# A change to a kernel

A Trainium2 kernel in Tile. Each change is traced through the code before it is run; then its result is given, and at the end why.

## The inputs

From the reference program:

~~~python
D_MODEL = 1024
BATCH = 1
SEQ = 256
DEPTH = 2
GRID_W = 64
CTX_LEN = 256
WIN_H = 8
WIN_W = 16
HD_A = 64
H_A = D_MODEL // 2 // HD_A
H_B = 4
DV_B = D_MODEL // 2 // H_B
DK_B = DV_B // 2
MLSTM_CHUNK = 64
HD_C = 128
H_C = D_MODEL // HD_C
KV_C = max(H_C // 4, 1)
Q_BLOCK = 128
ROPE_THETA = 10000.0
N_EXPERTS = 16
N_GROUPS = 4
EXP_PER_GROUP = N_EXPERTS // N_GROUPS
TOP_K = 2
D_FF_EXPERT = D_MODEL // 2
N_EVEN = (DEPTH + 1) // 2
N_ODD = DEPTH // 2
D_MIX = H_A * HD_A + H_B * DV_B
SIZES_EVEN = (H_A * HD_A, H_A * HD_A, H_A * HD_A,
              H_B * DK_B, H_B * DK_B, H_B * DV_B, H_B * DV_B, 4 * H_B)
D_IN_EVEN = sum(SIZES_EVEN)
SIZES_ODD = (H_C * HD_C, KV_C * HD_C, KV_C * HD_C)
D_IN_ODD = sum(SIZES_ODD)
EPS = 1e-6
NEG_BIG = -1e30
kernel_name = "hybrid_natten_mlstm_gqa_moe_prefix"
_drawn_inputs = setup_inputs
def setup_inputs(seed: int = 0) -> dict:
    key = jax.random.key(seed)
    ks = jax.random.split(key, 32)
    D = D_MODEL
    def nrm(k, shape, scale):
        return jax.random.normal(k, shape, jnp.float32) * scale
    i_b = nrm(ks[13], (N_EVEN, 2, H_B), 0.1)
    f_b = 3.0 + 3.0 * jax.random.uniform(ks[14], (N_EVEN, 2, H_B), jnp.float32)
    mlstm_gate_b = jnp.stack([i_b[:, 0], f_b[:, 0], i_b[:, 1], f_b[:, 1]], axis=1).reshape(N_EVEN, 4 * H_B)
    return {
        "x": nrm(ks[0], (BATCH, SEQ, D), 1.0),
        "c": nrm(ks[1], (BATCH, D), 1.0),
        "ctx": nrm(ks[2], (BATCH, CTX_LEN, D), 1.0),
        "c_ctx": nrm(ks[3], (D,), 1.0),
        "ada_w": nrm(ks[4], (DEPTH, D, 6 * D), 0.5 * D ** -0.5),
        "ada_b": nrm(ks[5], (DEPTH, 6 * D), 0.02),
        "norm_mix_g": 1.0 + nrm(ks[6], (DEPTH, D), 0.05),
        "norm_ffn_g": 1.0 + nrm(ks[7], (DEPTH, D), 0.05),
        "even_w_in": nrm(ks[8], (N_EVEN, D, D_IN_EVEN), D ** -0.5),
        "even_w_out": nrm(ks[9], (N_EVEN, D_MIX, D), D_MIX ** -0.5),
        "na_q_norm_g": 1.0 + nrm(ks[10], (N_EVEN, HD_A), 0.05),
        "na_k_norm_g": 1.0 + nrm(ks[11], (N_EVEN, HD_A), 0.05),
        "na_rpb": nrm(ks[12], (N_EVEN, H_A, 2 * WIN_H - 1, 2 * WIN_W - 1), 0.02),
        "mlstm_gate_b": mlstm_gate_b,
        "mlstm_norm_g": 1.0 + nrm(ks[15], (N_EVEN, H_B * DV_B), 0.05),
        "odd_w_in": nrm(ks[16], (N_ODD, D, D_IN_ODD), D ** -0.5),
        "odd_w_out": nrm(ks[17], (N_ODD, H_C * HD_C, D), (H_C * HD_C) ** -0.5),
        "gqa_q_norm_g": 1.0 + nrm(ks[18], (N_ODD, HD_C), 0.05),
        "gqa_k_norm_g": 1.0 + nrm(ks[19], (N_ODD, HD_C), 0.05),
        "router_w": nrm(ks[20], (D, N_EXPERTS), D ** -0.5),
        "router_b": nrm(ks[21], (N_EXPERTS,), 0.01),
        "exp_w1": nrm(ks[22], (DEPTH, N_EXPERTS, D, D_FF_EXPERT), D ** -0.5),
        "exp_w3": nrm(ks[23], (DEPTH, N_EXPERTS, D, D_FF_EXPERT), D ** -0.5),
        "exp_w2": nrm(ks[24], (DEPTH, N_EXPERTS, D_FF_EXPERT, D), D_FF_EXPERT ** -0.5),
    }
def setup_inputs(seed=0):
    import zlib
    import numpy as np
    out = dict(_drawn_inputs(seed))
    spreads = {}
    factors = {'na_q_norm_g': 8.0,
     'na_k_norm_g': 8.0,
     'na_rpb': 31.159,
     'mlstm_norm_g': 3.077,
     'gqa_q_norm_g': 8.0,
     'gqa_k_norm_g': 8.0}
    for name, (base, spread) in spreads.items():
        noise = np.random.default_rng([zlib.crc32(name.encode()), seed]).standard_normal(out[name].shape)
        drawn = base * np.exp(spread * noise) if base else spread * noise
        out[name] = __import__('jax').numpy.asarray(drawn.astype(out[name].dtype))
    for name, factor in factors.items():
        out[name] = (out[name] * factor).astype(out[name].dtype)
    return out
~~~

## The kernel

This version passes the check below. Parts that the changes do not touch are left out, as marked.

~~~python
import math
from contextlib import ExitStack
import concourse.bass as bass
import concourse.tile as tile
from concourse import mybir
F32 = mybir.dt.float32
F32R = mybir.dt.float32r
I32 = mybir.dt.int32
AF = mybir.ActivationFunctionType
OP = mybir.AluOpType
AX = mybir.AxisListType
PSUM = bass.MemoryType.PSUM
DRAM = bass.MemoryType.DRAM
P = 128
D = 1024
J = D // P
L = 256
S = 256
T = L + S
# ... lines 20 to 22 left out
H_C, HD_C, KV_C = 8, 128, 2
NE = 16
F = 512
EPS = 1e-6
NEG = -1e30
CAP, HALF = 128, 64
# ... lines 29 to 75 left out
def _model(tc, nc, ctx, A, out, dbg):
    V, SC, PE, GP, SY = nc.vector, nc.scalar, nc.tensor, nc.gpsimd, nc.sync
# ... lines 78 to 84 left out
    def wt_(shape, tag, dt=F32):
        pool = cur["late"] if tag in cur.get("lt", ()) else cur["wk"]
        return pool.tile(shape, dt, tag=tag, name=tag, bufs=cur["wb"].get(tag, 1))
# ... lines 88 to 103 left out
    def wtile(src, a, c, pool=None, t=None):
# ... lines 105 to 127 left out
    slots = const.tile([P, P], F32, name="slots")
    GP.iota(slots, pattern=[[1, P]], base=0, channel_multiplier=0, allow_small_or_imprecise_dtypes=True)
# ... lines 130 to 132 left out
    V.tensor_scalar(ident, jp, 0.0, None, op0=OP.is_equal)
# ... lines 134 to 139 left out
    V.tensor_scalar(home, pidx, float(T), None, op0=OP.add)
# ... lines 141 to 144 left out
    V.tensor_scalar(tri, jp, 0.0, None, op0=OP.is_gt)
    maskf = const.tile([P, P], F32, name="maskf")
    V.tensor_scalar(maskf, jp, 0.0, NEG, op0=OP.is_lt, op1=OP.mult)
    maskb = const.tile([P, P], F32, name="maskb")
    V.tensor_scalar(maskb, jp, 0.0, NEG, op0=OP.is_gt, op1=OP.mult)
# ... lines 150 to 157 left out
        V.tensor_scalar(x, src, mul, EPS, op0=OP.mult, op1=OP.add)
# ... lines 159 to 178 left out
    def square_sum(quads, j, tag, held=None):
# ... lines 180 to 195 left out
        n, nb = T, NB
# ... lines 197 to 205 left out
    def ada_tiles(l, g, pool=None):
        src = A["ada_w"][l].rearrange("(j p) c -> p j c", p=P)
        for k in range(J):
            yield wtile(src[:, k:k + 1, g * 2048:(g + 1) * 2048], 1, 2048, pool)
    def ada_group(l, g, tag="ad", tiles=None):
# ... lines 211 to 217 left out
        for v in range(2):
            src = pt.rearrange("p jj (v h r) -> p v h jj r", v=2, h=2)[:, v, :, :, 0:2]
            dst = mod[l][:, 2 * g + v].rearrange("p (h jj) m -> p h jj m", h=2)
# ... lines 221 to 227 left out
    def splitw(w, eng=V):
        a, b = w.shape[1:] if len(w.shape) == 3 else (1, w.shape[1])
        both = []
# ... lines 231 to 233 left out
        hi, lo = both
        SC.copy(hi, w)
        eng.tensor_tensor(lo, w, hi.bitcast(F32), op=OP.subtract)
# ... lines 237 to 242 left out
    def moe_shift(l, lat0, pool, tag, B2):
# ... lines 244 to 258 left out
        lp = pt_([P, nm * J * NE], tag)
        PE.matmul(lp, lhsT=ones, rhs=prod, start=True, stop=True)
        V.tensor_reduce(lgb, lp.rearrange("p (m j e) -> p m e j", m=nm, j=J), axis=AX.X, op=OP.add)
        yield brow, lgb
    def moe_front(l, lat0, A2, pool):
        n0 = lat0 * L
        n, nm = T - n0, 2 - lat0
        nb = n // P
# ... lines 267 to 270 left out
        def step(j):
# ... lines 272 to 291 left out
        def finish(rt, put_row, brow, lgb, counts=None):
# ... lines 293 to 297 left out
            rs = rt.tile([P, nb], F32, name="rs")
            rsqrt(rs, tp[:, :, 0], 1.0 / D, [P, nb])
# ... lines 300 to 306 left out
            R = lambda name, k=NE: rt.tile([P, nb, k], F32, name=name)
            g4 = [P, nb, 4, 4]
            v4 = lambda t: t.rearrange("p b (g e) -> p b g e", g=4)
            score, sel, t0, t1 = R("score"), R("sel"), R("t0"), R("t1")
            for b in range(nb):
                V.scalar_tensor_tensor(t1[:, b, :], tp[:, b, 32:32 + NE], rs[:, b:b + 1], lgb[:, b * P // L, :],
# ... lines 313 to 317 left out
            V.tensor_tensor(sel, score, rb[:, None, :].to_broadcast([P, nb, NE]), op=OP.add)
            rank, gs, grank = R("rank"), R("gs", 4), R("grank", 4)
            msk, pos, wts = R("msk"), R("pos"), R("wts")
            def ranks(dst, src, x, name):
                d = rt.tile([P, x, 4, 4], F32, name="d" + name)
                s4 = [P, x, 4, 4]
                V.tensor_tensor(d, src[:, :, None, :].to_broadcast(s4), src[:, :, :, None].to_broadcast(s4), op=OP.subtract)
                V.tensor_tensor(d, d, below[:, None].to_broadcast(s4), op=OP.is_gt)
                V.tensor_reduce(dst, d, axis=AX.X, op=OP.add)
            m4 = lambda t: t.rearrange("p b (g e) -> p (b g) e", g=4)
            ranks(m4(rank), m4(sel), 4 * nb, "e")
            V.scalar_tensor_tensor(t0, rank, 2.0, sel, op0=OP.is_lt, op1=OP.mult)
            V.tensor_reduce(gs, v4(t0), axis=AX.X, op=OP.add)
# ... lines 331 to 333 left out
            V.scalar_tensor_tensor(v4(msk), v4(rank), 2.0, grank[:, :, :, None].to_broadcast(g4), op0=OP.is_lt, op1=OP.mult)
            mx = R("mx", 1)
            pp = pt_([P, nb, NE], "t")
            for c in range(nb - 1):
                PE.matmul(pp[:, c + 1:, :], lhsT=ones, rhs=msk[:, c:c + 1, :].to_broadcast([P, nb - 1 - c, NE]),
# ... lines 339 to 342 left out
            V.tensor_scalar(t0, msk, -1e6, 1e6, op0=OP.mult, op1=OP.add)
            V.tensor_tensor(t1, score, msk, op=OP.mult)
            V.tensor_reduce(mx, t1, axis=AX.X, op=OP.add)
            V.reciprocal(mx, mx)
            V.tensor_tensor(pos, pp, t0, op=OP.add)
            V.tensor_tensor(wts, t1, mx.to_broadcast([P, nb, NE]), op=OP.mult)
            rows_half(1)
            return pos, wts, msk
        return step, finish
# ... lines 352 to 361 stand in the diff
        V.tensor_tensor(perm, rank[:, None, :].to_broadcast(sq_), slots[:, 0:DYN, None].to_broadcast(sq_), op=OP.is_equal)
        V.tensor_tensor(ahead, perm, slots[:, None, FIX:NE].to_broadcast(sq_), op=OP.mult)
        V.tensor_reduce(byrank, ahead, axis=AX.X, op=OP.add)
# ... lines 365 to 379 stand in the diff
        V.tensor_reduce(lst[:, 0, :], le, axis=AX.X, op=OP.add)
        V.tensor_tensor(le, le, ext[:, None, :].to_broadcast(sq_), op=OP.mult)
        V.tensor_reduce(lst[:, 1, :], le, axis=AX.X, op=OP.add)
        V.tensor_tensor(lst[:, 2, :], slots[:, 0:NX], lst[:, 1, :], op=OP.subtract)
        V.tensor_tensor(le, slots[:, None, 0:NE].to_broadcast(sq_), lst[:, 0, :, None].to_broadcast(sq_), op=OP.is_equal)
        V.tensor_tensor(le, le, cap[:, None, :].to_broadcast(sq_), op=OP.mult)
# ... lines 386 to 393 stand in the diff
                A["exp_w2"][l].rearrange("e (p j) d -> e p j d", p=P))
    below = const.tile([P, 4, 4], F32, name="below")
    V.tensor_tensor(below, slots[:, None, 0:4].to_broadcast([P, 4, 4]), slots[:, 0:4, None].to_broadcast([P, 4, 4]), op=OP.is_lt)
    V.tensor_scalar(below, below, -1.2e-38, None, op0=OP.mult)
    BIG = 6
    BLOCKS = [(0,), (1,), (8, 9), (2,), (3,), (10, 11), (4,), (5,), (12, 13), (6,), (7,), (14, 15)]
    class Stream:
        def __init__(self):
            self.w, self.ctl, self.reg, self.loaded = experts(0), None, {}, {}
            up = lambda i: [(l, x, q) for x in range(2) for q in range(2) for l in BLOCKS[i]]
            down = lambda i: [(l, 2, q) for q in range(2) for l in BLOCKS[i]]
            self.todo = [k for i in range(FIX) for k in up(i)] + [k for i in range(FIX) for k in down(i)]
            for i in range(FIX, len(BLOCKS) + 1):
                self.todo += (up(i) if i < len(BLOCKS) else []) + (down(i - 1) if i > FIX else [])
        def load(self):
            l, x, q = self.todo.pop(0)
            w = self.w[x]
            if l < FIX:
                src = w[l]
            else:
                if l not in self.reg:
                    c = NX + 1 + l
                    self.reg[l] = nc.values_load(self.ctl[0:1, c:c + 1], engines=[mybir.EngineType.SP], min_val=0, max_val=NE - 1)
                src = w[bass.ds(self.reg[l], 1)].rearrange("o p j f -> p (o j) f")
            m = 4 if x < 2 else 2
            self.loaded[l, x, q] = wtile(src[:, m * q:m * q + m, :], m, 2048 // m)
        def take(self, *key):
            while key not in self.loaded:
                self.load()
            return self.loaded[key]
    def moe_rows(finish, shift, rows, yacc, fst, st, rt, ahead1, stream):
        yr = None
        n, nb = T, NB
        w1, w3, w2 = experts(0)
        halves = {}
        def put_row(b, i, tp, r, shift):
            if i == 0:
                halves[b] = wt_([P, D], "xg")
# ... lines 432 to 438 left out
        cn = pt_([P, NE], "pj")
        def counts(msk):
            for b in range(nb):
                PE.matmul(cn, lhsT=ones, rhs=msk[:, b, :], start=(b == 0), stop=(b == nb - 1))
        pos, wts, msk = finish(rt, put_row, *shift, counts)
# ... lines 444 to 451 left out
        aux = rt.tile([P, nb, NE, 4], F32R, name="aux")
        lpos, lwts = rt.tile([P, nb, NE], F32, name="lpos"), rt.tile([P, nb, NE], F32, name="lwts")
        GP.memset(aux[:, :, :, 3].bitcast(F32), 0.0)
        def put_aux(aux, pos, wts):
            m = pos.shape[-1]
            SC.copy(aux[:, :, :, 1], wts)
            V.tensor_tensor(aux[:, :, :, 2], wts, aux[:, :, :, 1].bitcast(F32), op=OP.subtract)
            V.tensor_tensor(aux[:, :, :, 0], pcol[:, :, None].to_broadcast([P, nb, m]), pos, op=OP.subtract)
        put_aux(aux[:, :, 0:FIX], pos[:, :, 0:FIX], wts[:, :, 0:FIX])
# ... lines 461 to 478 left out
        ahead, source = [], parts()
        def part():
            while len(ahead) <= LOOK and None not in ahead:
                ahead.append(next(source, None))
            return ahead.pop(0)
        def one_hot(i):
            ls = BLOCKS[i]
            m = len(ls)
            src = (pos if i < FIX else lpos)[:, :, ls[0]:ls[0] + m, None]
            oh = wt_([P, nb, P], "oh", F32R)
            V.tensor_tensor(oh.rearrange("p b (l r) -> p b l r", l=m), slots[:, None, None, 0:P // m].to_broadcast([P, nb, m, P // m]),
                            src.to_broadcast([P, nb, m, P // m]), op=OP.is_equal)
            return oh
        def slot_rows(oh, auxcol, idx, we, m=1):
            tb = pt_([P, 4 * m], "ad")
            for b in range(nb):
                PE.matmul(tb, lhsT=oh[:, b], rhs=auxcol(b), start=(b == 0), stop=(b == nb - 1))
            for i in range(m):
                s = slice(P // m * i, P // m * (i + 1))
                V.tensor_scalar(idx[s], tb[s, 4 * i:4 * i + 1], home[s], None, op0=OP.add)
                V.tensor_reduce(we[s], tb[s, 4 * i + 1:4 * i + 3], axis=AX.X, op=OP.add)
            return tb
        def way_back(ohs, back):
            bp = pt_([P, T], "pj")
# ... lines 503 to 510 stand in the diff
        def scatter(ys, idx):
            GP.indirect_dma_start(out=yacc[:, :], out_offset=bass.IndirectOffsetOnAxis(ap=idx[:, :1], axis=0),
                                  in_=ys, in_offset=None, compute_op=OP.add)
        def table(i):
            l, m = BLOCKS[i][0], len(BLOCKS[i])
            IDX[i], WE[i] = wt_([P, 1], "idx", I32), wt_([P, 1], "we")
            oh = one_hot(i)
            tb = slot_rows(oh, lambda b: aux[:, b, l:l + m, :], IDX[i], WE[i], m)
            if m == 2:
                IDX2[i] = wt_([HALF, 1], "idx2", I32)
                V.tensor_tensor(IDX2[i], tb[HALF:, 4:5], home[HALF:], op=OP.add)
            if i:
                XG[i] = gather(IDX[i])
# ... lines 524 to 531 left out
        def x_turn(i):
            if is_small(i):
                XH[i] = wt_([P, J, P], "xh")
            else:
                XH[i], XL[i] = wt_([P, J, P], "xh", F32R), wt_([P, J, P], "xl", F32R)
# ... lines 537 to 541 left out
        def x_first(oh):
            XH[0], XL[0] = wt_([P, J, P], "xh", F32R), wt_([P, J, P], "xl", F32R)
            for h in range(2):
                xt = pt_([P, 4, P], "a")
                for j in range(4):
                    for b in range(nb):
                        PE.matmul(xt[:, j, :], lhsT=halves[b][:, (4 * h + j) * P:(4 * h + j + 1) * P], rhs=oh[:, b].bitcast(F32),
                                  start=(b == 0), stop=(b == nb - 1))
                if h == 0:
                    SC.activation(nothing, xt[:, 0, 0:1], AF.Silu)
                done = x_split(0, h, xt)
            return done
        def two_halves(out, lhsT, rhs, start, stop):
            with_last = PE.matmul(out[HALF:], lhsT=lhsT[:, HALF:], rhs=rhs[1], start=start, stop=stop)
            with tc.issue_after(with_last.ins):
                PE.matmul(out[0:HALF], lhsT=lhsT[:, 0:HALF], rhs=rhs[0], start=start, stop=stop)
        def up(i):
            H13[i] = []
            for x in range(2):
                h_ = pt_([P, F], "o")
# ... lines 562 to 570 left out
                for kk in range(4):
                    hi, lo = part()
                    for k in (2 * kk, 2 * kk + 1):
                        PE.matmul(h_, lhsT=XH[i][:, k, :], rhs=hi[:, k % 2, :], start=(k == 0), stop=False)
                        PE.matmul(h_, lhsT=XH[i][:, k, :], rhs=lo[:, k % 2, :], start=False, stop=False)
                        PE.matmul(h_, lhsT=XL[i][:, k, :], rhs=hi[:, k % 2, :], start=False, stop=(k == J - 1))
        def silu_product(ac, h1, h3):
            chunks = lambda t: t.rearrange("p (q k) -> p k q", k=4)
            a = ac.rearrange("p (k q) -> p k q", k=4)
            SC.activation(a, chunks(h1), AF.Silu)
            V.tensor_tensor(a, a, chunks(h3), op=OP.mult)
        def gated(i):
            AC[i] = wt_([P, F], "ac")
# ... lines 584 to 596 left out
        def down_(i):
# ... lines 598 to 600 left out
            for k in range(4):
                if is_small(i):
                    ws = [stream.take(l, 2, k // 2)[:, k % 2, :] for l in BLOCKS[i]]
                else:
                    hi, lo = part()
                for c in range(2):
# ... lines 607 to 610 left out
                    PE.matmul(yp[c], lhsT=AH[i][:, k, :], rhs=hi[:, s], start=(k == 0), stop=False)
                    PE.matmul(yp[c], lhsT=AH[i][:, k, :], rhs=lo[:, s], start=False, stop=False)
                    PE.matmul(yp[c], lhsT=AL[i][:, k, :], rhs=hi[:, s], start=False, stop=(k == 3))
                yield
            if i in DIR:
                Y[i] = wt_([P, D], "ys" if i < DIR[-1] else "xh", F32R), wt_([P, D], "xg", F32R)
# ... lines 617 to 620 left out
            elif is_small(i):
                ys = [wt_([P, D], "ys")[0:HALF] for _ in range(2)]
                for c in range(2):
                    s = slice(c * 512, (c + 1) * 512)
                    SC.activation(ys[0][:, s], yp[c][0:HALF], AF.Copy, scale=WE[i][0:HALF])
                    V.tensor_tensor(ys[1][:, s], yp[c][HALF:], WE[i][HALF:, 0:1].to_broadcast([HALF, 512]), op=OP.mult)
                scatter(ys[0], IDX[i][0:HALF])
                scatter(ys[1], IDX2[i])
            else:
                ys = wt_([P, D], "ys")
                for c in range(2):
                    SC.activation(ys[:, c * 512:(c + 1) * 512], yp[c], AF.Copy, scale=WE[i])
                scatter(ys, IDX[i])
            yield
        def residual0(j, ps):
            for m in range(2):
                s = slice(m * L, (m + 1) * L)
                V.scalar_tensor_tensor(XT[:, j, s], ps[:, s], mod[0][:, 5, j, m:m + 1], XT[:, j, s], op0=OP.mult, op1=OP.add)
        oh0 = table(0)
# ... lines 640 to 666 stand in the diff
            V.tensor_copy(px, pos[:, :, bass.ds(e, 1)].rearrange("p b o -> p (b o)"))
            V.tensor_scalar(px, px, off, None, op0=OP.subtract)
            wx = fb.tile([P, nb], F32, name="wx0")
            V.tensor_copy(wx, wts[:, :, bass.ds(e, 1)].rearrange("p b o -> p (b o)"))
            axx = fb.tile([P, nb, 1, 4], F32R, name="axx")
            V.memset(axx.bitcast(F32), 0.0)
            put_aux(axx, px[:, :, None], wx[:, :, None])
            idx, we = fb.tile([P, 1], I32, name="idxf"), fb.tile([P, 1], F32, name="wef")
# ... lines 675 to 684 stand in the diff
                    PE.transpose(xt[:, j, :], xg[:, (4 * i + j) * P:(4 * i + j + 1) * P], ident)
                V.tensor_copy(xs[:, 4 * i:4 * i + 4], xt)
            hh = []
            for wsrc in (w1, w3):
                src = wsrc[bass.ds(e, 1)].rearrange("o p j f -> p (o j) f")
# ... lines 690 to 696 stand in the diff
                        PE.matmul(h_, lhsT=xs[:, k, :], rhs=w[:, i, :], start=(k == 0), stop=(k == J - 1))
            ac = wt_([P, F], "ac")
            silu_product(ac, *hh)
            at = pt_([P, 4, P], "pj")
            for k in range(4):
                PE.transpose(at[:, k, :], ac[:, k * P:(k + 1) * P], ident)
            as_ = wt_([P, 4, P], "ah")
            V.tensor_copy(as_, at)
# ... lines 705 to 711 stand in the diff
                              start=(k == 0), stop=(k == 3))
            ys = wt_([P, D], "ys")
            SC.activation(ys[:, 0:512], yp[0], AF.Copy, scale=we)
            V.tensor_scalar(ys[:, 512:], yp[1], we, None, op0=OP.mult)
            for j in range(J):
                o = pt_([P, T], "a")
# ... lines 718 to 725 stand in the diff
            V.tensor_scalar(second, second.bitcast(F32), float(-HALF), None, op0=OP.add)
            for _ in range(PRE, LOOK + 1):
                ahead.append(next(source))
            for i in range(2, LEAD):
                table(i)
        n_ = len(BLOCKS)
        for i in range(n_ + 1):
            if i < n_:
# ... lines 734 to 736 left out
            if i == n_ - 1:
                backs = wt_([P, 2, T], "xg", F32R)
# ... lines 739 to 772 left out
        quads, held = pt_([P, T], "ad"), {}
        tags = ("a", "a", "o", "o", "pj", "t", "t", "a")
        for j0, j1 in ((0, 6), (6, 8)):
# ... lines 776 to 780 left out
            for j in range(j0, j1):
                sums(j)
                residual0(j, acc[j])
                square_sum(quads, j, "hi", held)
        return quads
    def moe_chip(finish, shift, fst, rt, rowp):
        n, nb = S, S // P
        w1, w3, w2 = experts(1)
        r_hi = rowp.tile([P, nb, D], F32R, name="r_hi")
        r_lo = rowp.tile([P, nb, D], F32R, name="r_lo")
        def put_row(b, i, tp, r, shift):
            t = wt_([P, F], "ac").rearrange("p (k q) -> p k q", k=J)
            hi, lo = halves_of(r_hi[:, b], i), halves_of(r_lo[:, b], i)
            V.scalar_tensor_tensor(t, tp, r, shift, op0=OP.mult, op1=OP.add)
            SC.copy(hi, t)
            GP.tensor_tensor(lo, t, hi.bitcast(F32), op=OP.subtract)
        cn = pt_([P, NE], "ad")
        def counts(msk):
            for b in range(nb):
                PE.matmul(cn, lhsT=ones, rhs=msk[:, b, :], start=(b == 0), stop=(b == nb - 1))
        pos, wts, msk = finish(rt, put_row, *shift, counts)
        fst.close()
        fb = fst.enter_context(tc.tile_pool(name="fb1", bufs=1, reuse_waits="tile"))
# ... lines 804 to 807 left out
        for t in acc:
            PE.matmul(t, lhsT=zero, rhs=zero[:, None, :].to_broadcast([P, 4, P]), start=True, stop=False, skip_group_check=True)
        QUART = HALF // 2
        MED = 5
        LAST = FIX + 1 + MED
        SMALL0 = LAST + 1
        LANES = SMALL0 + DYN - 1 - MED
        GROUPS = [(0, 1), (9, 10), (2, 3), (11, 12), (4, 5), (13, 14), (6, 7), (15, 16), (LAST,)]
        OH, X = {}, {}
        def pick(src, *parts):
            total = sum(len(ps) * width for ps, width in parts)
            ohs = wt_([P, nb, 4 * HALF], "oh", F32R)[:, :, 0:total]
            x = wt_([P, J, 4 * HALF], "x")[:, :, 0:total]
# ... lines 821 to 851 left out
        def up_small(h, xs, load):
            for half in range(2):
                ws = [[load(), load()] for _ in xs]
                for i in range(4):
                    k = 4 * half + i
                    side_by_side((h, 2 * c + e, xs[e][:, k, :], ws[e][c][:, i, :], k == 0, k == J - 1)
                                 for e in range(2) for c in range(2))
        def gated(h):
            ac = wt_([P, F], "ac")
            chunks = lambda t: t.rearrange("p (q k) -> p k q", k=4)
            a = ac[64:128].rearrange("p (k q) -> p k q", k=4)
            SC.activation(a, chunks(h[0:64]), AF.Silu)
            V.tensor_tensor(a, a, chunks(h[64:128]), op=OP.mult)
            return ac
        def a_turn(ac):
            at = pt_([P, 4, HALF], "ad")
            for k in range(4):
                PE.transpose(at[:, k, :], ac[64:128, k * P:(k + 1) * P], ident[64:128, 64:128])
            a = wt_([P, 4, HALF], "at")
# ... lines 871 to 874 left out
        def down_pair(both, load, shared):
            y = [pt_([P, 512], "o") for _ in range(2)]
            ws = {(q, i): load() for q in range(2) for i in range(2 - shared)}
            for q, c in [(q, c) for c in range(2) for q in range(2)]:
                ws.setdefault((q, 1), ws[q, 0])
                for k in (2 * q, 2 * q + 1):
                    for i, a in enumerate(both):
# ... lines 882 to 901 left out
        def weighted(ys, we):
            yh, yl = (wt_([P, D], t, F32R) for t in ("yh", "yl"))
            for c, y in enumerate(ys):
# ... lines 905 to 917 left out
        def pass_tiles():
            ex = {}
            def of(w, p):
                return w[p] if p < FIX else w[bass.ds(ex[p], 1)].rearrange("o p j f -> p (o j) f")
            for es in GROUPS:
                es = [e for e in es if e != FIX + 1]
                for e in es:
                    if e >= FIX:
                        c = nx + 1 + e
                        ex[e] = nc.values_load(ctl[0:1, c:c + 1], engines=[mybir.EngineType.SP], min_val=0, max_val=NE - 1)
                small = es[0] >= SMALL0
                for e, q in [(e, q) for q in range(2) for e in es] if small else [(e, q) for e in es for q in range(2)]:
                    for w in (w1, w3):
                        yield of(w, e)[:, 4 * q:4 * q + 4, :], 4, F
                for q in range(2):
                    for e in es:
                        yield (of(w2, e)[:, 2 * q:2 * q + 2, :], 2, D) if e != LAST else (of(w2, e)[:, :, q * 512:(q + 1) * 512], 4, 512)
        tiles, early = pass_tiles(), []
        load = lambda: early.pop(0) if early else wtile(*next(tiles))
        srcs = [next(tiles) for _ in range(12)]
        early.extend(wtile(*src) if i not in (XS, YT) else None for i, src in enumerate(srcs))
        if XS < 12:
            early[XS] = wtile(*srcs[XS], t=wt_([P, 2048], "x"))
        if YT < 12:
            early[YT] = [wtile(srcs[YT][0][:, i:i + 1], 1, D, t=wt_([P, D], t)) for i, t in enumerate(("yh", "yl"))]
        R = lambda name, *k: rt.tile([P, *k], F32, name=name)
# ... lines 944 to 950 stand in the diff
        pt = y[:, 0:nb * DYN * DYN].rearrange("p (b r e) -> p b r e", b=nb, r=DYN)
        V.memset(pw, FAR)
        for t, src in enumerate((pos, wts)):
            for b in range(nb):
                V.tensor_tensor(pt[:, b], perm, src[:, b, None, FIX:].to_broadcast(sq_), op=OP.mult)
            V.tensor_reduce(pr[:, t], pt, axis=AX.X, op=OP.add)
            V.tensor_copy(pw[:, t, :, 0:FIX], src[:, :, 0:FIX])
        for l, r, m in RANKS:
            V.tensor_copy(pw[:, :, :, l:l + m].rearrange("p t b l -> p (t b) l"), pr[:, :, :, r:r + m].rearrange("p t b l -> p (t b) l"))
        V.tensor_copy(pw[:, 1, :, FIX + 1], pw[:, 1, :, FIX])
        V.tensor_scalar(pw[:, 0, :, FIX + 1], pw[:, 0, :, FIX], float(HALF), None, op0=OP.subtract)
        V.tensor_scalar(pw[:, 0], pw[:, 0], 1e3, None, op0=OP.min)
        first = pick(pos, (range(FIX), HALF))
        for _ in first:
            pass
        pp = pt_([32, S], "ad")
        for b in range(nb):
            PE.transpose(pp[:, b * P:(b + 1) * P], pw[:, 0, b, :], ident)
        SC.copy(posT[0:32], pp)
        cap, big = R("cap", NE), R("big", DYN)
        V.memset(cap, float(HALF))
# ... lines 972 to 978 stand in the diff
            wp = pt_([P, S + 1], "ad")
            w = QUART if small else HALF
            for c in range(P // w):
                e = es[c % m]
                oh, i = OH[e]
                for b in range(nb):
                    PE.matmul(wp[w * c:w * c + w, S:], lhsT=oh[:, b, i].bitcast(F32), rhs=pw[:, 1, b, e:e + 1],
                              start=(b == 0), stop=(b == nb - 1))
            row = wt_([P, P], "row", F32R)
            r = P // w // m
            V.tensor_copy(row.rearrange("p (r m w) -> p r m w", r=r, m=m),
                          ident[:, None, es[0]:es[0] + m, None].to_broadcast([P, r, m, w]))
# ... lines 991 to 999 left out
        def later():
            at_ = pw[:, 0]
            yield from pick(at_, (range(9, 13), QUART), (range(2, 4), HALF))
            yield from pick(at_, (range(4, 6), HALF), (range(13, 17), QUART))
            yield from pick(at_, (range(6, SMALL0), HALF))
        dst = out.rearrange("(j p) t -> p j t", p=P)
        def residual1(j, ps):
            V.scalar_tensor_tensor(XT[:, j, L:], ps, mod[1][:, 5, j, 1:2], XT[:, j, L:], op0=OP.mult, op1=OP.add)
# ... lines 1008 to 1014 stand in the diff
                V.tensor_copy(px, pos[:, :, bass.ds(e, 1)])
                V.tensor_scalar(px, px, off, None, op0=OP.subtract)
                wx = fb.tile([P, nb, 1], F32, name="wx")
                V.tensor_copy(wx, wts[:, :, bass.ds(e, 1)])
                oh = fb.tile([P, nb, HALF], F32R, name="ohf")
                x = wt_([P, J, HALF], "y")
                V.tensor_tensor(oh, slots[:, None, 0:HALF].to_broadcast([P, nb, HALF]), px.to_broadcast([P, nb, HALF]), op=OP.is_equal)
                for _ in picked(oh, x, HALF):
# ... lines 1023 to 1028 left out
                spread(wp, lambda b: px[:, b, :].to_broadcast([P, P]), nb)
                we = fb.tile([P, 1], F32, name="wef")
# ... lines 1031 to 1034 left out
                s1, s3, s2 = (w[bass.ds(e, 1)].rearrange("o p j f -> p (o j) f") for w in (w1, w3, w2))
                ex = [w[bass.ds(e, 1)].rearrange("o p j f -> p (o j) f") for w in (w1, w3, w2)]
                srcs = [(w[:, 4 * q:4 * q + 4, :], 4, F) for q in range(2) for w in ex[0:2]]
                srcs += [(ex[2][:, 2 * q:2 * q + 2, :], 2, D) for q in range(2)]
                load = lambda: wtile(*srcs.pop(0))
                h = pt_([P, F], "o")
                up([h], [x], load)
                y = down_one(a_turn(gated(h)), load)
                ys = wt_([P, F], "ac")
                SC.activation(ys, y, AF.Copy, scale=we)
                for j in range(J):
                    o = pt_([P, S], "a")
                    PE.matmul(o, lhsT=ys[:, j % 4 * P:(j % 4 + 1) * P], rhs=back[:, j // 4, :], start=True, stop=True)
                    residual1(j, o)
                SY.dma_start(dst, XT[:, :, L:])
        AHEAD = [(2, 2), (1, 1), (1, 1), (0, 0), (2, 2)] + [(0, 0)] * 4
        picks, prev = later(), None
        for es in GROUPS:
            shared, small = FIX in es, es[0] >= SMALL0
            acs = []
            if shared:
                hs = [pt_([P, F], "o") for _ in es]
                up(hs, [X[e] for e in es], load)
                acs = [gated(h) for h in hs]
                put_back(*prev, False)
            else:
                for e in es[0:1] if small else es:
                    h = pt_([P, F], "o")
                    if small:
                        up_small(h, [X[e] for e in es], load)
                    else:
                        up([h], [X[e]], load)
# ... lines 1067 to 1074 left out
            if len(es) == 2:
                if not small:
                    ats.append(a_turn(acs[1]))
                ys = [down_small(ats[0], load)] if small else down_pair(ats, load, shared)
                for _ in range(after):
                    next(picks)
                prev = (*weighted(ys, we), backs)
        yh, yl = (wt_([P, F], t, F32R) for t in ("yh", "yl"))
# ... lines 1083 to 1091 left out
        for j0 in (0, 4):
# ... lines 1093 to 1096 left out
            for j in range(j0, j0 + 4):
                residual1(j, acc[j // 2][:, j % 2, :])
                if j % 2:
                    SY.dma_start(dst[:, j - 1:j + 1, :], XT[:, j - 1:j + 1, L:])
        further()
    m0 = ExitStack()
    zp = m0.enter_context(tc.tile_pool(name="zp", bufs=1, reuse_waits="tile"))
# ... lines 1104 to 1108 left out
    cur.update(wk=wk, wb={"hi": 2, "lo": 2, "y": 3, "p": 3, "mx": 4, "sm": 4, "rd": 4, "rn": 2})
# ... lines 1110 to 1141 left out
        V.tensor_tensor(h_lo[j], y, h_hi[j].bitcast(F32), op=OP.subtract)
    xst.close()
    at = ExitStack()
# ... lines 1145 to 1149 left out
    def mm3(ps, hi, lo, xhi, xlo, first, last, flip=False):
        f = (lambda a, b, **k: PE.matmul(ps, lhsT=b, rhs=a, **k)) if flip else (lambda a, b, **k: PE.matmul(ps, lhsT=a, rhs=b, **k))
        f(hi, xhi, start=first, stop=False)
        f(lo, xhi, start=False, stop=False)
        f(hi, xlo, start=False, stop=last)
    first = [pt_([P, T], t) for t in ("pj", "o")]
    for k in range(J):
        for ps, (hi, lo) in zip(first, parts):
            mm3(ps, hi[:, k, :], lo[:, k, :], h_hi[k], h_lo[k], k == 0, k == J - 1)
    def proj_fm(w, m, tag="pj"):
        hi, lo = splitw(w[:, :, m * P:(m + 1) * P])
# ... lines 1161 to 1164 left out
    def proj_tm(c0, put):
        ps = [pt_([P, 512], t) for t in ("pj", "o", "a", "o")]
        for kk in range(4):
# ... lines 1168 to 1170 left out
            hi, lo = splitw(w[:, i0:i0 + 2, :])
# ... lines 1172 to 1220 left out
    def attention(pr):
        nb_ = ap.tile([P, 2, 6, 64], F32, tag="nab", name="nab", bufs=2)
        SY.dma_start(nb_, A["nabias"][:, 2 * pr:2 * pr + 2])
        for lat in range(2):
# ... lines 1225 to 1254 left out
            if not lat:
                both = zp.tile([P, 2, T], F32R, tag="qz", name="oa", bufs=5)
# ... lines 1257 to 1266 left out
    def gates():
# ... lines 1268 to 1272 left out
        for r in range(2):
            src = wg.rearrange("p j (r fi x) -> p j r fi x", r=2, fi=2)[:, :, r]
            hi, lo = (t.rearrange("p j (fi r x) -> p j r fi x", fi=2, r=2)[:, :, r, :, 0:4] for t in (ghi, glo))
# ... lines 1276 to 1280 left out
        V.tensor_scalar(gz, ps, gbias, None, op0=OP.add)
# ... lines 1282 to 1286 left out
        V.tensor_scalar(b_, a_, 1.0, None, op0=OP.add)
        V.tensor_scalar(c_, b_, -1.0, None, op0=OP.add)
        V.tensor_tensor(c_, a_, c_, op=OP.subtract)
        SC.activation(a_, b_, AF.Ln)
        V.reciprocal(b_, b_)
        V.tensor_tensor(c_, c_, b_, op=OP.mult)
        V.tensor_tensor(a_, a_, c_, op=OP.add)
# ... lines 1294 to 1303 left out
        V.tensor_tensor_scan(fc, one, lf, 0.0, op0=OP.mult, op1=OP.add)
# ... lines 1305 to 1338 left out
        V.tensor_scalar(jp, ones, dep, 0.0, op0=OP.mult, op1=OP.mult)
# ... lines 1340 to 1397 left out
    def mlstm_tail(h):
# ... lines 1399 to 1401 left out
        num, rds = [], []
# ... lines 1403 to 1431 left out
        V.tensor_tensor(t, tp, mo[h], op=OP.mult)
# ... lines 1433 to 1435 left out
        V.tensor_tensor(om_lo[h], t, om_hi[h].bitcast(F32), op=OP.subtract)
# ... lines 1437 to 1443 left out
    def out_part(xs, k0, nk, tags):
        for m in range(J):
# ... lines 1446 to 1448 left out
            hi, lo = splitw(w[:, :, m * P - c0:m * P - c0 + P])
# ... lines 1450 to 1475 left out
    frp = fst.enter_context(tc.tile_pool(name="fr0", bufs=1, side="right", reuse_waits="tile"))
    stream0 = Stream()
    A2, B2 = affine(0, 3, "ffn")
    step, finish = moe_front(0, 0, A2, frp)
# ... lines 1480 to 1491 left out
    rt = st.enter_context(tc.tile_pool(name="rt0", bufs=1, reuse_waits="tile"))
    wk = st.enter_context(tc.tile_pool(name="ew0", bufs=2, reuse_waits="tile"))
# ... lines 1494 to 1546 left out
        V.tensor_scalar(dst, ps, g, None, op0=OP.mult)
# ... lines 1548 to 1557 left out
        V.tensor_tensor(d, d, t, op=OP.add)
    def heads(todo, tags, other=iter(())):
# ... lines 1560 to 1569 left out
        for i, h in enumerate(todo):
            q = h < H_C
            dst, t0 = (q1[h], L) if q else (k1[:, h - H_C, :], 0)
# ... lines 1573 to 1588 left out
    def values():
        w = first_w[1280]
        ps = [pt_([P, 256], t) for t in ("pj", "o", "ad", "o")]
        for half in range(2):
            hi, lo = splitw(w[:, 4 * half:4 * half + 4, :])
# ... lines 1594 to 1625 left out
    def out_half1(k0):
        for c in range(2):
            w = wtile(w_out1[:, k0:k0 + 4, c * 512:(c + 1) * 512], 4, 512)
            for m in range(4):
                hi, lo = splitw(w[:, :, m * P:(m + 1) * P])
# ... lines 1631 to 1669 left out
    frp = fst.enter_context(tc.tile_pool(name="fr1", bufs=1, side="right", reuse_waits="tile"))
    A2, B2 = affine(1, 3, "ffn")
    *_, shift = moe_shift(1, 1, frp, "pj", B2)
    step, finish = moe_front(1, 1, A2, frp)
# ... lines 1674 to 1679 left out
    rt = st.enter_context(tc.tile_pool(name="rt1", bufs=1, reuse_waits="tile"))
# ... lines 1681 to 1750 left out
~~~

## The check

Each version is built for the chip and then run in the instruction-level simulator with its race detector on. The run must end, and the outputs must be finite and agree with the reference within bounds. A version can fail by a data race, a semaphore race, a deadlock, NaN or inf, wrong values, a read of memory that it has not written, or a refusal by the build. The simulator fills memory that was never written with NaN and refuses most reads of bytes that still belong to an earlier tile. Tile gives a tile its slot at its first write; tiles of one tag take their slots in the order in which the code first writes them, while other ready work may be reordered; a deadlock over slots is found when the kernel is built.

## Change 1, to the kernel above

~~~diff
--- before.py
+++ after.py
@@ -352,10 +352,10 @@
     FIX = 2
     DYN = NE - FIX
     NX = 16
-    def ranked(cn, both, lanes, ctl):
+    def ranked(cn, scratch, space, lanes, ctl):
         sq_ = [P, DYN, DYN]
-        ahead, perm = (both[:, i * DYN * DYN:(i + 1) * DYN * DYN].rearrange("p (r e) -> p r e", r=DYN) for i in range(2))
-        key, rank, byrank = (both[:, (2 * DYN + i) * DYN:][:, 0:DYN] for i in range(3))
+        ahead, perm = (t[:, 0:DYN * DYN].rearrange("p (r e) -> p r e", r=DYN) for t in (scratch, space))
+        key, rank, byrank = (space[:, (DYN + i) * DYN:][:, 0:DYN] for i in range(3))
         V.scalar_tensor_tensor(key, cn[:, FIX:], float(NE), slots[:, 0:DYN], op0=OP.mult, op1=OP.subtract)
         V.tensor_tensor(ahead, key[:, None, :].to_broadcast(sq_), key[:, :, None].to_broadcast(sq_), op=OP.is_gt)
         V.tensor_reduce(rank, ahead, axis=AX.X, op=OP.add)
@@ -365,15 +365,17 @@
         for l, r, m in lanes:
             V.tensor_copy(ctl[:, NX + 1 + l:][:, 0:m], byrank[0:1, r:r + m])
         return rank, perm
-    def blocks_beyond(rt, cn, cap, step, n, y, ctl):
-        R = lambda name, *k: rt.tile([P, *k], F32, name=name)
-        over, ext, inc, lst = R("over", NE), R("ext", NE), R("inc", NE), R("lst", 3, NX)
+    def blocks_beyond(rt, cn, cap, step, n, ctl):
+        over, ext, inc = (rt.tile([P, NE], F32, name=name) for name in ("over", "ext", "inc"))
         V.tensor_tensor(over, cn, cap, op=OP.subtract)
         V.tensor_scalar(ext, over, 0.0, None, op0=OP.is_gt)
         for k in range(1, n // step):
             V.scalar_tensor_tensor(ext, over, float(k * step), ext, op0=OP.is_gt, op1=OP.add)
         V.tensor_tensor_scan(inc, ones[:, 0:NE], ext, 0.0, op0=OP.mult, op1=OP.add)
         V.tensor_copy(ctl[:, NX:NX + 1], inc[0:1, NE - 1:NE])
+        return ext, inc
+    def block_list(pool, ext, inc, cap, step, y):
+        lst, num = y[:, NX * NE:(NE + 3) * NX].rearrange("p (t x) -> p t x", t=3), pool.tile([1, NX], I32, name="num")
         le = y[:, 0:NX * NE].rearrange("p (x e) -> p x e", e=NE)
         sq_ = [P, NX, NE]
         V.tensor_tensor(le, inc[:, None, :].to_broadcast(sq_), slots[:, 0:NX, None].to_broadcast(sq_), op=OP.is_le)
@@ -386,8 +388,8 @@
         V.tensor_reduce(lst[:, 1, :], le, axis=AX.X, op=OP.add)
         V.scalar_tensor_tensor(lst[:, 2, :], lst[:, 2, :], float(step), lst[:, 1, :], op0=OP.mult, op1=OP.add)
         V.tensor_scalar(lst[:, 0, :], lst[:, 0, :], float(NE - 1), None, op0=OP.min)
-        V.tensor_copy(ctl[:, 0:NX], lst[0:1, 0, :])
-        return lst
+        V.tensor_copy(num, lst[0:1, 0, :])
+        return lst, num
     def experts(l):
         return (A["exp_w1"][l].rearrange("e (p j) f -> e p j f", p=P),
                 A["exp_w3"][l].rearrange("e (p j) f -> e p j f", p=P),
@@ -503,8 +505,8 @@
             for b in range(nb):
                 PE.transpose(bp[:, b * P:(b + 1) * P], ohs[:, b].bitcast(F32), ident)
             SC.copy(back, bp)
-        def gather(idx, tag="xg"):
-            xg = wt_([P, D], tag)
+        def gather(idx):
+            xg = wt_([P, D], "xg")
             GP.indirect_dma_start(out=xg, out_offset=None, in_=rows[:, :],
                                   in_offset=bass.IndirectOffsetOnAxis(ap=idx[:, :1], axis=0))
             return xg
@@ -640,27 +642,22 @@
         nx = NX
         ctl = rt.tile([1, nx + 1 + NE], I32, name="ctl")
         stream.ctl = ctl
-        space = wt_([P, F], "ac")
-        rank, perm = ranked(cn, space, ((FIX, 0, DYN),), ctl)
+        space = rt.tile([P, (DYN + 3) * DYN], F32, name="space")
+        rank, perm = ranked(cn, wt_([P, F], "ac"), space, ((FIX, 0, DYN),), ctl)
         cap = rt.tile([P, NE], F32, name="cap")
         V.memset(cap, float(CAP))
         V.tensor_scalar(cap[:, FIX:], rank, BIG - 0.5, float(CAP - HALF), op0=OP.is_lt, op1=OP.mult)
         V.tensor_scalar(cap[:, FIX:], cap[:, FIX:], float(HALF), None, op0=OP.add)
-        y = wt_([P, T], "y")
-        lst = blocks_beyond(rt, cn, cap, CAP, n, y, ctl)
-        for dst, src in ((lpos, pos), (lwts, wts)):
-            for b in range(0, nb, 2):
-                t = y[:, 0:2 * DYN * DYN].rearrange("p (b r e) -> p b r e", b=2, r=DYN)
-                for i in range(2):
-                    V.tensor_tensor(t[:, i], perm, src[:, b + i, None, FIX:].to_broadcast([P, DYN, DYN]), op=OP.mult)
-                V.tensor_reduce(dst[:, b:b + 2, FIX:], t, axis=AX.X, op=OP.add)
+        ext, inc = blocks_beyond(rt, cn, cap, CAP, n, ctl)
+        turned0 = x_first(oh0)
         for _ in range(PRE):
             ahead.append(next(source))
         todo = nc.values_load(ctl[0:1, nx:nx + 1], min_val=0, max_val=nx)
         est = ExitStack()
         fb = est.enter_context(tc.tile_pool(name="fb0", bufs=1, reuse_waits="tile"))
         with tc.For_i(0, todo, 1) as it:
-            e = nc.values_load(ctl[0:1, bass.ds(it, 1)], min_val=0, max_val=NE - 1)
+            lst, num = block_list(fb, ext, inc, cap, CAP, wt_([P, T], "y"))
+            e = nc.values_load(num[0:1, bass.ds(it, 1)], min_val=0, max_val=NE - 1)
             off = fb.tile([P, 1], F32, name="off")
             V.tensor_copy(off, lst[:, 2, bass.ds(it, 1)])
             px = fb.tile([P, nb], F32, name="px")
@@ -675,10 +672,10 @@
             ohs = wt_([P, nb, P], "oh", F32R)
             V.tensor_tensor(ohs, slots[:, None, :].to_broadcast([P, nb, P]), px[:, :, None].to_broadcast([P, nb, P]), op=OP.is_equal)
             slot_rows(ohs, lambda b: axx[:, b, 0, :], idx, we)
-            xg = gather(idx, "hi")
+            xg = gather(idx)
             back = wt_([P, T], "y")
             way_back(ohs, back)
-            xs = wt_([P, J, P], "xh")
+            xs = wt_([P, D], "xg").rearrange("p (j r) -> p j r", j=J)
             for i in range(2):
                 xt = pt_([P, 4, P], "a")
                 for j in range(4):
@@ -690,7 +687,7 @@
                 h_ = pt_([P, F], "o")
                 hh.append(h_)
                 for kk in range(4):
-                    w = wt_([P, 1024], ("xl", "ys")[kk % 2]).rearrange("p (a b) -> p a b", a=2)
+                    w = wt_([P, 1024], "ys").rearrange("p (a b) -> p a b", a=2)
                     SY.dma_start(w, src[:, 2 * kk:2 * kk + 2, :])
                     for i in range(2):
                         k = 2 * kk + i
@@ -705,7 +702,7 @@
             src = w2[bass.ds(e, 1)].rearrange("o p j d -> p (o j) d")
             yp = [pt_([P, 512], "t") for _ in range(2)]
             for k in range(4):
-                w = wt_([P, D], ("xl", "ys")[k % 2])
+                w = wt_([P, D], "ys")
                 SY.dma_start(w, src[:, k, :])
                 for c in range(2):
                     PE.matmul(yp[c], lhsT=as_[:, k, :], rhs=w[:, c * 512:(c + 1) * 512],
@@ -718,8 +715,14 @@
                 PE.matmul(o, lhsT=ys[:, j * P:(j + 1) * P], rhs=back, start=True, stop=True)
                 residual0(j, o)
         est.close()
-        turned0 = x_first(oh0)
         table(1)
+        y = wt_([P, T], "y")
+        for dst, src in ((lpos, pos), (lwts, wts)):
+            for b in range(0, nb, 2):
+                t = y[:, 0:2 * DYN * DYN].rearrange("p (b r e) -> p b r e", b=2, r=DYN)
+                for i in range(2):
+                    V.tensor_tensor(t[:, i], perm, src[:, b + i, None, FIX:].to_broadcast([P, DYN, DYN]), op=OP.mult)
+                V.tensor_reduce(dst[:, b:b + 2, FIX:], t, axis=AX.X, op=OP.add)
         with tc.issue_after(turned0.ins):
             put_aux(aux[:, :, FIX:], lpos[:, :, FIX:], lwts[:, :, FIX:])
             second = aux[:, :, FIX + BIG:, 0].rearrange("p b (i l) -> p b i l", l=2)[:, :, :, 1]
@@ -944,7 +947,8 @@
         nx = NX
         ctl = rt.tile([1, nx + 1 + LANES], I32, name="ctl")
         RANKS = ((FIX, 0, 1), (FIX + 2, 1, MED), (SMALL0, MED + 1, DYN - 1 - MED))
-        rank, perm = ranked(cn, wt_([P, F], "ac"), RANKS, ctl)
+        space = wt_([P, F], "ac")
+        rank, perm = ranked(cn, space[:, 256:], space, RANKS, ctl)
         sq_ = [P, DYN, DYN]
         pw, pr = R("pw", 2, nb, 32), R("pwr", 2, nb, DYN)
         y = wt_([P, T], "y")
@@ -972,7 +976,7 @@
         V.tensor_scalar(big, rank, float(MED), float(QUART), op0=OP.is_le, op1=OP.mult)
         V.tensor_scalar(cap[:, FIX:], rank, 0.0, float(HALF), op0=OP.is_equal, op1=OP.mult)
         V.scalar_tensor_tensor(cap[:, FIX:], big, float(QUART), cap[:, FIX:], op0=OP.add, op1=OP.add)
-        lst = blocks_beyond(rt, cn, cap, HALF, n, y, ctl)
+        ext, inc = blocks_beyond(rt, cn, cap, HALF, n, ctl)
         def way(es):
             m = len(es)
             small = es[0] >= SMALL0
@@ -1008,7 +1012,8 @@
         def further():
             todo = nc.values_load(ctl[0:1, nx:nx + 1], min_val=0, max_val=nx)
             with tc.For_i(0, todo, 1) as it:
-                e = nc.values_load(ctl[0:1, bass.ds(it, 1)], min_val=0, max_val=NE - 1)
+                lst, num = block_list(fb, ext, inc, cap, HALF, wt_([P, T], "y"))
+                e = nc.values_load(num[0:1, bass.ds(it, 1)], min_val=0, max_val=NE - 1)
                 off = fb.tile([P, 1], F32, name="off")
                 V.tensor_copy(off, lst[:, 2, bass.ds(it, 1)])
                 px = fb.tile([P, nb, 1], F32, name="px")
~~~

### Trace

1. The diff, hunk by hunk.
- `ranked`: takes `scratch` (holds `ahead`) and `space` (holds `perm`, `key`, `rank`, `byrank`).
- `blocks_beyond` is split; new `block_list` puts `lst` inside `y` and a new I32 tile `num` in `pool`; `ctl[:, 0:NX]` loses its write.
- `gather`: tag is always "xg".
- `moe_rows`: `space` becomes an `rt` tile, scratch is an "ac" tile; `x_first(oh0)` moves before the loop; `block_list` runs in the loop on a "y" tile.
- Loop body: `xg` "hi" to "xg", `xs` "xh" to "xg", weight tiles all "ys".
- After the loop: the `lpos`/`lwts` block, on a new "y" tile.
- `moe_chip`: one "ac" tile serves as `space`, `space[:, 256:]` as scratch; `block_list` runs in `further` on a "y" tile.

2. Offsets in `ranked`, DYN = 14. `perm` is columns 0:196. `key` starts at (14+0)*14 = 196, `rank` at 210, `byrank` at 224 and ends at 238. In `moe_rows`, `space` has (14+3)*14 = 238 columns, an exact fit, 952 bytes a partition. `ahead` is 0:196 of a 512-column tile. In `moe_chip`, `ahead` is 256:452 of the same tile as `space`, above 238 and below 512. The four views are disjoint in both callers. `key` is written first, then `ahead`, `rank`, `perm`, `ahead` again, `byrank`, each before its read.

3. Offsets in `block_list`. `le` is `y[:, 0:256]`; `lst` is `y[:, 256:(16+3)*16]` = 256:304, 48 columns, three rows of 16, inside T = 512. Row 0 is written by `V.tensor_reduce(lst[:, 0, :], le, ...)`, row 1 by the next reduce, row 2 by `V.tensor_tensor(lst[:, 2, :], slots[:, 0:NX], lst[:, 1, :], op=OP.subtract)`, all ahead of their reads. Inputs `ext`, `inc`, `cap` are `rt` tiles, written before the loop and only read in it, so each trip computes the same list. All operands are SBUF and start at partition 0.

4. Who still reads `ctl[:, 0:16]`? `todo` reads column 16, written by `V.tensor_copy(ctl[:, NX:NX + 1], ...)`. `Stream.load` reads `c = NX + 1 + l` for l from 2 to 15, columns 19 to 32, written by `ranked` with lanes (2, 0, 14). `pass_tiles` reads `nx + 1 + e`, also above 16. Both per-trip loads now name `num`. No printed line reads the unwritten columns.

5. `num` across trips. Trip 0 writes `num` by `V.tensor_copy(num, lst[0:1, 0, :])`, then sequencers load `num[0, 0]`; trip 1 rewrites it and loads `num[0, 1]`; the last possible trip loads index 15 of 16, since `max_val=nx` bounds `todo` at 16. Can the rewrite in trip k+1 overtake the load of trip k? `tc.For_i(0, todo, 1)` uses the default back edge, a drain and all-engine barrier, which separates trips. Within a trip the load is a traced read of a tile written one line earlier. Values are clamped by the `min` with NE-1 = 15, matching `max_val`.

6. Tag "y" in the `moe_rows` loop. The first "y" tile is last read by `V.tensor_copy(off, lst[:, 2, bass.ds(it, 1)])`. `back` is first written by `SC.copy(back, bp)` in `way_back`, whose input `ohs` depends on `px`, hence on `off`. The list tile is therefore finished before `back` needs a slot, and one slot is enough. Before the change a "y" tile was scratch just ahead of the loop; now that tile is not allocated there. In `further`, `x = wt_([P, J, HALF], "y")` is filled from `oh`, which also depends on `off`; the same chain frees the slot in time.

7. Tag "xg" in the loop. `xg` is gathered, transposed in two halves into `xt`, and `V.tensor_copy(xs[:, 4 * i:4 * i + 4], xt)` writes `xs`. At i = 0 `xs` takes its slot; the i = 1 transposes read `xg` columns 512:1024. With two free slots both live together. With only one free slot, `xs` needs `xg` released: the i = 1 transposes need a second "a" PSUM tile while the first is unread. The tuple `("a", "a", "o", "o", "pj", "t", "t", "a")` over `(0, 6)` suggests two "a" accumulators alive at once, which would let that case resolve as well; the body is left out.

8. What else holds "xg" at loop entry? `halves[b] = wt_([P, D], "xg")` for b = 0 to 3. `x_first` accumulates over all four b into one `xt[:, j, :]`, and does so for h = 0 and 1, so all four tiles are alive together: "xg" has at least four slots. In the old order `halves` lived across the loop, which explains the old tags "hi" and "xh". Now `x_first(oh0)` precedes the loop and is the last printed reader of `halves`. `table(0)` gathers nothing, because of `if i:`. Four slots are free for two tiles. Lines 432 to 438 and 444 to 451 are left out and could read `halves` only earlier.

9. Tags "xh" and "xl". `XH[0]`, `XL[0]` are now written before the loop and read by `up(0)` after it. Does the loop ask for those tags? The three former uses are the lines changed to "xg" and "ys"; no printed loop line names "xh" or "xl". The tiles stay untouched through the loop. `x_first` uses PSUM tag "a" twice, both consumed by `x_split` before the loop, and reads `oh0`, so that "oh" slot is released earlier than before, ahead of `ohs`.

10. Tag "ys". A trip allocates 8 up-weight tiles, 4 down-weight tiles and the final `ys`, each 4 KiB a partition. Each weight tile is written by one DMA and read by two matmuls whose other inputs (`xs`, `as_`) do not depend on a later "ys" tile, apart from `as_`, which follows the first eight. Tile kk+1 can take a slot once the matmuls of kk end. The final `ys` is written from `yp`, and the matmuls that read weight tile 3 do not depend on it. Even a single slot gives a chain without a cycle.

11. The moved `lpos`/`lwts` block. It reads `perm` after the loop. The loop allocates `ac = wt_([P, F], "ac")`, so a `perm` in that tag would be at risk; `perm` now sits in the `rt` tile `space`, and the "ac" scratch dies at the `byrank` reduce. `t` covers 0:392 of `y`, both halves written before each reduce. Readers: `put_aux(aux[:, :, FIX:], lpos...)` follows the block; `one_hot(i)` reads `lpos` only for i >= 2, and `table(1)` before the block reads `pos` and `aux[:, b, 1:2, :]`, written by the first `put_aux` and, in its last column, by `GP.memset`. The loop reads `pos` and `wts`, never `lpos`.

12. `moe_chip` lifetimes. `perm` and `rank` remain in one "ac" tile and are last read at the `pt` products and the `cap` lines, before any `gated`. `y` is now released after the `pr` reduces. `fb` is opened at the top of `moe_chip`, so `num` has its pool inside `further`.

13. Space. `rt` loses `lst` (192 bytes) and gains 952 in layer 0; `fb` gains 64 bytes. `xs` is 4 KiB like other "xg" tiles, so no tag grows. The total cannot be formed from the printed lines.

14. Weighing. No printed line shows a fault. What remains is possible only: about 0.8 KiB more SBUF against an unseen total, and slot counts in omitted lines. The riskiest new access is `xs` and `xg` sharing "xg", closed by `turned0 = x_first(oh0)` standing before the loop and freeing four slots. The version is expected to pass.

Verdict before the run: it passes the check (chance of passing: 80 in 100).

### Result

The version passed the check. It also gave the right result on a Trainium2 chip.

## Why change 1 passed

A near version deadlocked:

~~~text
DeadlockException: Deadlock detected!
Tile lo_3495 (needed by I-3408, BassTileLoopBlock from kernel.py::658) is waiting for a slot of tag 'lo' (without tag= or offset=, a tile's tag is its name) of pool 'ew0' (bufs=4); only 2 of that tag's slots are held (by lo_3384, lo_3388), but this control-flow block can't start until as many are free as its body uses.
If the tiles on a line above must be live at the same time, raise bufs= for their tag or give some of them another tag.
  line 1752, in kernel: with _tile.TileContext(nc) as tc:
~~~

From that version to this one:

~~~diff
--- before.py
+++ after.py
@@ -506,6 +506,6 @@
                 PE.transpose(bp[:, b * P:(b + 1) * P], ohs[:, b].bitcast(F32), ident)
             SC.copy(back, bp)
-        def gather(idx, tag="xg"):
-            xg = wt_([P, D], tag)
+        def gather(idx):
+            xg = wt_([P, D], "xg")
             GP.indirect_dma_start(out=xg, out_offset=None, in_=rows[:, :],
                                   in_offset=bass.IndirectOffsetOnAxis(ap=idx[:, :1], axis=0))
@@ -673,8 +673,8 @@
             V.tensor_tensor(ohs, slots[:, None, :].to_broadcast([P, nb, P]), px[:, :, None].to_broadcast([P, nb, P]), op=OP.is_equal)
             slot_rows(ohs, lambda b: axx[:, b, 0, :], idx, we)
-            xg = gather(idx, "hi")
+            xg = gather(idx)
             back = wt_([P, T], "y")
             way_back(ohs, back)
-            xs = wt_([P, 1024], "hi").rearrange("p (j r) -> p j r", j=J)
+            xs = wt_([P, D], "xg").rearrange("p (j r) -> p j r", j=J)
             for i in range(2):
                 xt = pt_([P, 4, P], "a")
@@ -688,5 +688,5 @@
                 hh.append(h_)
                 for kk in range(4):
-                    w = wt_([P, 1024], ("lo", "ys")[kk % 2]).rearrange("p (a b) -> p a b", a=2)
+                    w = wt_([P, 1024], "ys").rearrange("p (a b) -> p a b", a=2)
                     SY.dma_start(w, src[:, 2 * kk:2 * kk + 2, :])
                     for i in range(2):
@@ -703,5 +703,5 @@
             yp = [pt_([P, 512], "t") for _ in range(2)]
             for k in range(4):
-                w = wt_([P, D], ("lo", "ys")[k % 2])
+                w = wt_([P, D], "ys")
                 SY.dma_start(w, src[:, k, :])
                 for c in range(2):
~~~

The weak place is entry to `with tc.For_i(0, todo, 1) as it:` in `moe_rows`. The deciding rule comes from the message: while some of a tag's slots are held by tiles that its body does not use, a control-flow block cannot start until as many are free as its body uses.

Moving `turned0 = x_first(oh0)` ahead of the loop keeps `XH[0]` and `XL[0]` live across it, which likely explains why the body leaves "xh" and "xl"; their slot counts are not printed.

The near version put every second weight tile in "lo". `("lo", "ys")[kk % 2]` gives 2 tiles for each of `w1` and `w3`, and `("lo", "ys")[k % 2]` gives 2 more, 6 a trip. The tag had 4 slots, 2 of them held by lo_3384 and lo_3388. These are likely weight parts from `for _ in range(PRE): ahead.append(next(source))`, consumed by `part()` only after the loop; `parts` is not printed. Two free slots were too few, those tiles were not released before the loop could start, and lo_3495 waited for ever.

This version writes `w = wt_([P, 1024], "ys")` and `w = wt_([P, D], "ys")`. No printed line in `moe_rows` takes a "ys" tile before the loop, so the tag is likely empty at entry. The body now allocates no "lo" tile on any printed line. The repair also moves `xg` and `xs` from "hi" to "xg", a tag the message does not report.

The trace in hindsight. Steps 8 and 9 decided it, by counting holders at loop entry. The entry rule was missed: step 10 argued only from reuse inside a trip and never asked who holds "ys" at entry.

Step 7 is false in "would let that case resolve as well". By the message, one free slot among several is not enough; the body's two "xg" tiles likely need two (not run). The near version deadlocked with two slots free.

Step 7 guessed the "a" count. Step 6 has the same gap as step 10: its "one slot is enough" counts only reuse inside a trip, and by the message that does not hold for a tag with more slots of which some are held at entry. Step 8 inferred its slot count from the code, and step 9 rested on the unprinted `x_split`. Step 2 miscounts: `ranked` makes five views (`ahead`, `perm`, `key`, `rank`, `byrank`), not four, though they are disjoint as it says. The result settles the SBUF and slot doubts of steps 13 and 14.

To carry over. When a change retags tiles inside a `tc.For_i` body or moves work ahead of the loop, list for each tag the body uses the tiles still held at entry, prefetched ones included. Where some of a tag's slots are held at entry by tiles that the body does not use, compare the free slots with what the whole body uses, since reuse within a trip did not rescue a partly held tag here.
